# Attention value and denominator matmuls packed by output partitions, epilogue with a shorter chain, and layer-norm tail in two fused Vector steps

A Trainium2 kernel in raw Bass for eight cores, reviewed for correctness before it was run.

## The reference

~~~python
import jax, jax.numpy as jnp
from jax import lax
import numpy as np
D_MODEL = 1024
BATCH = 8
SEQ = 2048
DEPTH = 1
HEAD_DIM = 64
A_HEADS = 8
A_KV_HEADS = 2
B_HEADS = 8
B_KV_HEADS = 2
A_WIDTH = A_HEADS * HEAD_DIM
A_KV_WIDTH = A_KV_HEADS * HEAD_DIM
B_WIDTH = B_HEADS * HEAD_DIM
B_KV_WIDTH = B_KV_HEADS * HEAD_DIM
WINDOW = 128
BLOCK = 128
GRID_W = 64
ROPE_THETA = 10000.0
QK_EPS = 1e-6
LN_EPS = 1e-5
DN_ALPHA = (2.0 * DEPTH) ** 0.25
DN_BETA = (8.0 * DEPTH) ** -0.25
IN_SPLITS = (A_WIDTH, A_KV_WIDTH, A_KV_WIDTH, A_WIDTH,
             B_WIDTH, B_KV_WIDTH, B_KV_WIDTH, B_WIDTH,
             D_MODEL, D_MODEL)
IN_WIDTH = sum(IN_SPLITS)
IN_OFFSETS = tuple(int(v) for v in np.cumsum(IN_SPLITS)[:-1])
V_COLUMNS = (2, 6)
kernel_name = "hybrid_gated_window_axial_gqa_deepnorm"
def layer_norm(x, g, b):
    xf = x.astype(jnp.float32)
    mu = jnp.mean(xf, axis=-1, keepdims=True)
    var = jnp.mean(jnp.square(xf - mu), axis=-1, keepdims=True)
    y = (xf - mu) * lax.rsqrt(var + LN_EPS) * g.astype(jnp.float32) + b.astype(jnp.float32)
    return y.astype(x.dtype)
def rms_norm_heads(t, g):
    tf = t.astype(jnp.float32)
    y = tf * lax.rsqrt(jnp.mean(jnp.square(tf), axis=-1, keepdims=True) + QK_EPS) * g.astype(jnp.float32)
    return y.astype(t.dtype)
def axial_rope(t, row_idx, col_idx):
    half = HEAD_DIM // 2
    axis_pairs = half // 2
    freqs = ROPE_THETA ** (-jnp.arange(axis_pairs, dtype=jnp.float32) / axis_pairs)
    ang = jnp.concatenate([row_idx[:, None] * freqs, col_idx[:, None] * freqs], axis=-1)
    cos = jnp.cos(ang)[None, :, None, :]
    sin = jnp.sin(ang)[None, :, None, :]
    tf = t.astype(jnp.float32)
    t1, t2 = tf[..., :half], tf[..., half:]
    out = jnp.concatenate([t1 * cos - t2 * sin, t2 * cos + t1 * sin], axis=-1)
    return out.astype(t.dtype)
def windowed_sink_attention(q, k, v, sink):
    bsz, seq, _, dh = q.shape
    nblk = seq // BLOCK
    grp = A_HEADS // A_KV_HEADS
    qb = q.reshape(bsz, nblk, BLOCK, A_KV_HEADS, grp, dh)
    def band(t):
        tb = t.reshape(bsz, nblk, BLOCK, A_KV_HEADS, dh)
        tp = jnp.pad(tb, ((0, 0), (1, 1), (0, 0), (0, 0), (0, 0)))
        return jnp.concatenate([tp[:, :-2], tp[:, 1:-1], tp[:, 2:]], axis=2)
    kw, vw = band(k), band(v)
    s = jnp.einsum('bnqkgd,bnskd->bnkgqs', qb, kw).astype(jnp.float32) * (dh ** -0.5)
    blk = jnp.arange(nblk)
    q_pos = blk[:, None] * BLOCK + jnp.arange(BLOCK)[None, :]
    k_pos = (blk[:, None] - 1) * BLOCK + jnp.arange(3 * BLOCK)[None, :]
    dist = jnp.abs(q_pos[:, :, None] - k_pos[:, None, :])
    valid = (dist <= WINDOW) & (k_pos[:, None, :] >= 0) & (k_pos[:, None, :] < seq)
    slopes = jnp.exp2(-8.0 * (jnp.arange(A_HEADS, dtype=jnp.float32) + 1.0) / A_HEADS)
    slopes = slopes.reshape(A_KV_HEADS, grp)[None, None, :, :, None, None]
    s = s - slopes * dist.astype(jnp.float32)[None, :, None, None, :, :]
    s = jnp.where(valid[None, :, None, None, :, :], s, -jnp.inf)
    sink_l = sink.astype(jnp.float32).reshape(A_KV_HEADS, grp)[None, None, :, :, None, None]
    m = jnp.maximum(jnp.max(s, axis=-1, keepdims=True), sink_l)
    p = jnp.exp(s - m)
    denom = jnp.sum(p, axis=-1, keepdims=True) + jnp.exp(sink_l - m)
    p = (p / denom).astype(v.dtype)
    out = jnp.einsum('bnkgqs,bnskd->bnqkgd', p, vw)
    return out.reshape(bsz, seq, A_HEADS * dh)
def blockwise_global_attention(q, k, v):
    bsz, seq, _, dh = q.shape
    nblk = seq // BLOCK
    grp = B_HEADS // B_KV_HEADS
    qb = q.reshape(bsz, nblk, BLOCK, B_KV_HEADS, grp, dh).transpose(1, 0, 2, 3, 4, 5)
    scale = dh ** -0.5
    def one_block(q_blk):
        s = jnp.einsum('bqkgd,bskd->bkgqs', q_blk, k).astype(jnp.float32) * scale
        p = jax.nn.softmax(s, axis=-1).astype(v.dtype)
        return jnp.einsum('bkgqs,bskd->bqkgd', p, v)
    out = lax.map(one_block, qb)
    return out.transpose(1, 0, 2, 3, 4, 5).reshape(bsz, seq, B_HEADS * dh)
def hybrid_layer(x, w_in, b_gate, sink_a, qnorm_b, knorm_b, w_proj_a, w_proj_b, w_out, ln_g, ln_b,
                 row_idx, col_idx):
    bsz, seq, _ = x.shape
    h = x @ w_in
    qa, ka, va, za, qb, kb, vb, zb, ga, gb = jnp.split(h, IN_OFFSETS, axis=-1)
    ya = windowed_sink_attention(qa.reshape(bsz, seq, A_HEADS, HEAD_DIM),
                                 ka.reshape(bsz, seq, A_KV_HEADS, HEAD_DIM),
                                 va.reshape(bsz, seq, A_KV_HEADS, HEAD_DIM), sink_a)
    ya = (ya * jax.nn.silu(za)) @ w_proj_a
    qh = axial_rope(rms_norm_heads(qb.reshape(bsz, seq, B_HEADS, HEAD_DIM), qnorm_b), row_idx, col_idx)
    kh = axial_rope(rms_norm_heads(kb.reshape(bsz, seq, B_KV_HEADS, HEAD_DIM), knorm_b), row_idx, col_idx)
    yb = blockwise_global_attention(qh, kh, vb.reshape(bsz, seq, B_KV_HEADS, HEAD_DIM))
    yb = (yb * jax.nn.silu(zb)) @ w_proj_b
    gate_a = jax.nn.sigmoid(ga + b_gate[:D_MODEL])
    gate_b = jax.nn.sigmoid(gb + b_gate[D_MODEL:])
    y = (gate_a * ya + gate_b * yb) @ w_out
    return layer_norm(DN_ALPHA * x + y, ln_g, ln_b)
def setup_inputs(seed: int = 0) -> dict:
    key = jax.random.key(seed)
    ks = jax.random.split(key, 12)
    x = jax.random.normal(ks[0], (BATCH, SEQ, D_MODEL), jnp.float32)
    col_scale = jnp.concatenate([
        jnp.full((w,), DN_BETA if i in V_COLUMNS else 1.0, jnp.float32)
        for i, w in enumerate(IN_SPLITS)])
    w_in = jax.random.normal(ks[1], (DEPTH, D_MODEL, IN_WIDTH), jnp.float32) * (D_MODEL ** -0.5) * col_scale
    b_gate = 0.02 * jax.random.normal(ks[2], (DEPTH, 2 * D_MODEL), jnp.float32)
    sink_a = 0.5 * jax.random.normal(ks[3], (DEPTH, A_HEADS), jnp.float32)
    qnorm_b = 1.0 + 0.02 * jax.random.normal(ks[4], (DEPTH, HEAD_DIM), jnp.float32)
    knorm_b = 1.0 + 0.02 * jax.random.normal(ks[5], (DEPTH, HEAD_DIM), jnp.float32)
    w_proj_a = jax.random.normal(ks[6], (DEPTH, A_WIDTH, D_MODEL), jnp.float32) * (A_WIDTH ** -0.5) * DN_BETA
    w_proj_b = jax.random.normal(ks[7], (DEPTH, B_WIDTH, D_MODEL), jnp.float32) * (B_WIDTH ** -0.5) * DN_BETA
    w_out = jax.random.normal(ks[8], (DEPTH, D_MODEL, D_MODEL), jnp.float32) * (D_MODEL ** -0.5) * DN_BETA
    ln_g = 1.0 + 0.02 * jax.random.normal(ks[9], (DEPTH, D_MODEL), jnp.float32)
    ln_b = 0.02 * jax.random.normal(ks[10], (DEPTH, D_MODEL), jnp.float32)
    return {"x": x, "w_in": w_in, "b_gate": b_gate, "sink_a": sink_a, "qnorm_b": qnorm_b,
            "knorm_b": knorm_b, "w_proj_a": w_proj_a, "w_proj_b": w_proj_b, "w_out": w_out,
            "ln_g": ln_g, "ln_b": ln_b}
def reference(x, w_in, b_gate, sink_a, qnorm_b, knorm_b, w_proj_a, w_proj_b, w_out, ln_g, ln_b):
    seq = x.shape[1]
    rows = seq // GRID_W
    grid_r, grid_c = jnp.meshgrid(jnp.arange(rows), jnp.arange(GRID_W), indexing='ij')
    row_idx = grid_r.reshape(-1).astype(jnp.float32)
    col_idx = grid_c.reshape(-1).astype(jnp.float32)
    h = x
    for layer in range(DEPTH):
        h = hybrid_layer(h, w_in[layer], b_gate[layer], sink_a[layer], qnorm_b[layer], knorm_b[layer],
                         w_proj_a[layer], w_proj_b[layer], w_out[layer], ln_g[layer], ln_b[layer],
                         row_idx, col_idx)
    return h
~~~

## The kernel before

This version passed the check below.

Parts that the change does not touch are left out, as marked.

~~~python
import contextlib
import numpy as np
import concourse.bass as bass
import concourse.mybir as mybir
from concourse.bass_utils import run_bass_kernel_spmd
F32 = mybir.dt.float32
BF16 = mybir.dt.bfloat16
F32R = mybir.dt.float32r
AF = mybir.ActivationFunctionType
ALU = mybir.AluOpType
SEQ = 2048
DM = 1024
QK_EPS = 1e-6
LN_EPS = 1e-5
DN_ALPHA = 2.0 ** 0.25
ENGS = ("pe", "act", "dve", "pool", "sp")
DMA_POOL = {"sp": 12, "pool": 12, "act": 4}
class Op:
    __slots__ = ("idx", "eng", "fn", "dma", "deps", "signal", "cnt", "pos", "dsem", "dval")
    def __init__(self, idx, eng, fn, dma):
        self.idx = idx
        self.eng = eng
# ... lines 23 to 30 left out
class Sched:
    def __init__(self, nc):
# ... lines 33 to 36 left out
        self.rd_dma = {}
    def op(self, eng, fn, reads=(), writes=(), dma=False):
        o = Op(len(self.ops), eng, fn, dma)
        deps = set()
# ... lines 41 to 71 left out
    def emit(self, es):
# ... lines 73 to 93 left out
        esem = {e: es.enter_context(nc.semaphore(f"es_{e}")) for e in ("pe", "act", "dve", "pool")}
        dsems = {q: [es.enter_context(nc.semaphore(f"ds_{q}{i}")) for i in range(n)]
# ... lines 96 to 144 left out
        def _(eng):
            run_stream("dve", eng)
        @block.gpsimd
        def _(eng):
            run_stream("pool", eng)
def build_program():
    nc = bass.Bass("TRN2", target_bir_lowering=False)
    d_xT = nc.dram_tensor("xT", [4, 128, 4096], F32, kind="ExternalInput").ap()
    d_x = nc.dram_tensor("x", [SEQ, DM], F32, kind="ExternalInput").ap()
    d_ws = nc.dram_tensor("ws", [128, 8192], F32, kind="ExternalInput").ap()
    d_wg = nc.dram_tensor("wg", [7, 128, 4096], F32, kind="ExternalInput").ap()
    d_wpa = nc.dram_tensor("wpa", [128, 4096], F32, kind="ExternalInput").ap()
    d_wpb = nc.dram_tensor("wpb", [128, 4096], F32, kind="ExternalInput").ap()
    d_wo = nc.dram_tensor("wo", [128, 8192], F32, kind="ExternalInput").ap()
    d_cvec = nc.dram_tensor("cvec", [128, 20], F32, kind="ExternalInput").ap()
    d_gqk = nc.dram_tensor("gqk", [128, 128], F32, kind="ExternalInput").ap()
    d_lng = nc.dram_tensor("lng", [128, DM], F32, kind="ExternalInput").ap()
    d_lnb = nc.dram_tensor("lnb", [128, DM], F32, kind="ExternalInput").ap()
    d_cs = nc.dram_tensor("cs", [128, 1024], F32, kind="ExternalInput").ap()
    d_bias = nc.dram_tensor("biasA", [128, 8 * 384], F32, kind="ExternalInput").ap()
    d_ident = nc.dram_tensor("ident", [128, 128], F32, kind="ExternalInput").ap()
    d_den = [nc.dram_tensor(f"den{i}", [1024], F32, kind="Internal").ap() for i in range(3)]
    d_out = nc.dram_tensor("out", [SEQ, DM], F32, kind="ExternalOutput").ap()
    with contextlib.ExitStack() as es:
        def sb(name, shape, dt):
            return es.enter_context(nc.sbuf_tensor(name, shape, dt))
        XT = sb("XT", [128, 4, 8, 512], BF16)
        SZR = sb("SZ", [128, 4096], F32)
        QB = sb("QB", [128, 4, 4, 512], BF16)
        KB = sb("KB", [128, SEQ], BF16)
        VX = sb("VX", [128, 16, 384], BF16)
        WROT = sb("WROT", [128, 2, 8, 512], BF16)
        WR = sb("WR", [128, 8192], F32)
        PT = sb("PT", [128, 4, 2, 512], BF16)
        G = sb("G", [128, 3, 512], F32)
        E = sb("E", [128, 3, 2, 512], F32)
        R = sb("R", [128, 2, 512], F32)
        D = sb("D", [128, 3, 8], F32)
        QA = sb("QA", [128, 2, 4, 512], BF16)
        KA = sb("KA", [128, SEQ], BF16)
        BIASC = sb("BIASC", [128, 8, 768], BF16)
        T = sb("T", [128, 4096], F32)
        LNG = sb("LNG", [128, DM], F32)
        LNB = sb("LNB", [128, DM], F32)
        CV = sb("CV", [128, 20], F32)
        CVH = sb("CVH", [128, 16], F32)
        ESINK = sb("ESINK", [128, 4], F32)
        IDENT = sb("IDENT", [128, 128], BF16)
        GQK = sb("GQK", [128, 128], F32)
        SS = sb("SS", [128, 2, 10], F32)
        RS = sb("RS", [128, 2, 10], F32)
        STT = sb("STT", [128, 2, 12], F32)
        MV = sb("MV", [128, 2, 2], F32)
        SM = sb("SM", [128, 2, 4], F32)
        NHALF = sb("NHALF", [128, 1], F32)
        SCR = sb("SCR", [128, 12], F32)
        PS = es.enter_context(nc.psum_tensor("PS", [128, 8, 512], F32))
        PSF = PS[:].rearrange("p b f -> p (b f)")
        WS = SZR[:].bitcast(BF16).rearrange("p (k c) -> p k c", k=8)
        SZ = SZR[:].bitcast(BF16).rearrange("p (n c t) -> p n c t", n=2, c=8)
        TAB = T[:, 0:4096].rearrange("p (a t d) -> p a t d", a=4, t=16)
        MT = T[:, 0:2048].bitcast(BF16).rearrange("p (c t) -> p c t", c=8)
        XB = [T[:, 2048 + 1024 * i:3072 + 1024 * i] for i in range(2)]
        QBF = QB[:].rearrange("p n c t -> p n (c t)").bitcast(F32)
        QAF = QA[:].rearrange("p n c t -> p n (c t)").bitcast(F32)
        XB += [QBF[:, i, :] for i in range(3)] + [QAF[:, i, :] for i in range(2)]
        WPA = WR[:, 0:2048].bitcast(BF16).rearrange("p (c o) -> p c o", c=4)
        WPB = WR[:, 2048:4096].bitcast(BF16).rearrange("p (c o) -> p c o", c=4)
        WO = WR[:, 4096:8192].bitcast(BF16).rearrange("p (c o) -> p c o", c=8)
        CS = WR[:, 0:1024].rearrange("p (a t d) -> p a t d", a=2, t=16)
        SQ = [WR[:, 1024 + 640 * i:1664 + 640 * i] for i in range(2)]
        RA = [WR[:, 2304 + 640 * i:2944 + 640 * i] for i in range(2)]
        RB = [WR[:, 3584 + 640 * i:4224 + 640 * i] for i in range(2)]
        RC = [WR[:, 4864 + 640 * i:5504 + 640 * i] for i in range(2)]
        QO = [WR[:, 6144 + 320 * i:6464 + 320 * i].bitcast(BF16) for i in range(2)]
        RG_SZ, RG_W, RG_T = ("RG", "SZ"), ("RG", "W"), ("RG", "T")
        RG_Q0, RG_Q1 = ("RG", "Q0"), ("RG", "Q1")
        RG_B = [("RG", "B", n) for n in range(4)]
        RG_B0, RG_B1, RG_B2 = RG_B[0:3]
        RG_Q = [RG_Q0, RG_Q1]
        s = Sched(nc)
        def pk(b, h=None):
            return [("PS", b, 0), ("PS", b, 1)] if h is None else [("PS", b, h)]
        def mm(out, lhsT, rhs, start, stop, reads, writes, skip=False):
            s.op("pe", lambda e: e.matmul(out, lhsT=lhsT, rhs=rhs, start=start, stop=stop, skip_group_check=skip),
                 reads=reads, writes=writes)
        def act(out, in_, func, reads, writes, bias=None, scale=None):
            kw = {}
            if bias is not None:
# ... lines 234 to 236 left out
            s.op("act", lambda e: e.activation(out=out, in_=in_, func=func, **kw), reads=reads, writes=writes)
        def tt(eng, out, in0, in1, op, reads, writes):
            s.op(eng, lambda e: e.tensor_tensor(out=out, in0=in0, in1=in1, op=op), reads=reads, writes=writes)
        def stt(out, in0, scalar, in1, op0, op1, reads, writes):
            s.op("dve", lambda e: e.scalar_tensor_tensor(out=out, in0=in0, scalar=scalar, in1=in1, op0=op0, op1=op1),
                 reads=reads, writes=writes)
        def dma(eng, out, in_, reads, writes):
            s.op(eng, lambda e: e.dma_start(out=out, in_=in_), reads=reads, writes=writes, dma=True)
        sw_n = [0]
        def switch(rg):
            k = sw_n[0]
            sw_n[0] += 1
            s.op("dve", lambda e: e.memset(SCR[:, k:k + 1], 0.0), writes=[rg])
        def load_ws(kc, after=()):
            dma("pool", WS[:, kc, :], d_ws[:, kc * 1024:(kc + 1) * 1024], [RG_SZ] + list(after), [("WS", kc)])
        def load_xt(n, k0, k1, after=()):
            dma("pool", XT[:, n, k0:k1, :], d_xT[n, :, k0 * 512:k1 * 512].rearrange("p (k t) -> p k t", t=512),
                list(after), [("XT", n, k) for k in range(k0, k1)])
        def wg_piece(g, slot, q):
            dma("pool", WROT[:, slot, 2 * q:2 * q + 2, :],
                d_wg[g, :, q * 1024:(q + 1) * 1024].rearrange("p (k c) -> p k c", c=512), [], [("W", slot, q)])
        bg = []
        def background(fn, tag=None):
            bg.append((tag, fn))
        def flush(tag):
            k = max([i for i, b_ in enumerate(bg) if b_[0] == tag], default=-1)
            for _ in range(k + 1):
                bg.pop(0)[1]()
        def load_wg(i):
            for q in range(4):
                background((lambda q: lambda: wg_piece(seq[i], i % 2, q))(q), ("WG", i))
        dma("sp", CV[:], d_cvec, [], [("CV",)])
        dma("sp", CS, d_cs.rearrange("p (a t d) -> p a t d", a=2, t=16), [RG_W], [("CS",)])
        dma("sp", GQK[:], d_gqk, [], [("GQK",)])
        load_ws(0)
        load_xt(0, 0, 2)
        load_ws(1)
        load_ws(2)
        load_xt(0, 2, 4)
        s.op("pool", lambda e: e.memset(VX[:, :, 64:128], 1.0), writes=[("VX1", 0)])
        s.op("pool", lambda e: e.memset(VX[:, :, 256:320], 1.0), writes=[("VX1", 1)])
        s.op("pool", lambda e: e.memset(NHALF[:], -0.5), writes=[("NHALF",)])
        load_ws(3, [("WS", 0)])
        load_ws(4, [("WS", 0)])
        load_xt(0, 4, 6, [("WS", 1)])
        load_ws(5, [("WS", 2)])
        load_ws(6, [("XT", 0, 2)])
        load_xt(0, 6, 8, [("WS", 3)])
        load_ws(7, [("WS", 4)])
        dma("pool", IDENT[:], d_ident, [], [("IDENT",)])
        load_xt(1, 0, 4, [("WS", 5)])
        load_xt(1, 4, 8, [("WS", 6)])
        act(ESINK[:], CV[:, 16:20], AF.Exp, reads=[("CV",)], writes=[("ESINK",)])
        s.op("dve", lambda e: e.tensor_scalar_mul(out=CVH[:], in0=CV[:, 0:16], scalar1=0.5),
             reads=[("CV",)], writes=[("CVH",)])
        for qk in range(2):
            for hf in range(2):
                g_own = GQK[:, 64 * qk + 32 * hf:64 * qk + 32 * hf + 32].unsqueeze(1).to_broadcast([128, 16, 32])
                tt("dve", TAB[:, qk, :, 32 * hf:32 * hf + 32], CS[:, 0], g_own, ALU.mult,
                   [("GQK",), ("CS",), RG_T, RG_W], [("TAB", qk, hf)])
                stt(TAB[:, 2 + qk, :, 32 * hf:32 * hf + 32], CS[:, 1], 1.0 if hf == 0 else -1.0, g_own,
                    ALU.mult, ALU.mult, [("GQK",), ("CS",), RG_T, RG_W], [("TAB", 2 + qk, hf)])
        KTAB = [("TAB", a, h) for a in range(4) for h in range(2)]
        def s_part(t, kc, bk, part):
            n, tt_ = t // 4, t % 4
            xs = XT[:, n, kc, tt_ * 128:(tt_ + 1) * 128]
            rd = [("XT", n, kc), ("WS", kc), RG_SZ]
            if part == 0:
                mm(PS[:, bk, 0:512], xs, WS[:, kc, 0:512], kc == 0, kc == 7, rd, pk(bk))
            elif part == 1:
                mm(PS[:, bk + 1, 0:384], xs, WS[:, kc, 512:896], kc == 0, kc == 7, rd, pk(bk + 1))
            else:
                mm(PS[:, bk + 1, 384:512], WS[:, kc, 896:1024], xs, kc == 0, kc == 7, rd, pk(bk + 1))
        def s_mm(t, bk):
            for part in (1, 2, 0) if t > 3 else (1, 0):
                for kc in range(8):
                    s_part(t, kc, bk, part)
        def ka_first(kc):
            mm(PS[:, 4, :], WS[:, kc, 896:1024], XT[:, 0, kc, :], kc == 0, kc == 7,
               [("XT", 0, kc), ("WS", kc), RG_SZ], pk(4))
        def s_copy(t, bk):
            vdst = VX[:, t, :].rearrange("p (g s d) -> p g s d", g=2, s=3)[:, :, 0:3:2, :]
            vsrc = PS[:, bk + 1, 128:384].rearrange("p (g s d) -> p g s d", g=2, s=2)
            act(vdst, vsrc, AF.Copy, pk(bk + 1), [("V", t)])
            if t > 3:
                act(KA[:, t * 128:(t + 1) * 128], PS[:, bk + 1, 384:512], AF.Copy, pk(bk + 1), [("KA", t)])
        def s_rope(t, bk):
            i = t % 2
            pq = PSF[:, bk * 512:bk * 512 + 640]
            for qk, lo, nh in ((0, 0, 8), (1, 512, 2)):
                for a, dst, kd in ((0, RA[i], "RA"), (2, RB[i], "RB")):
                    tab = TAB[:, a + qk, t, :].unsqueeze(1).to_broadcast([128, nh, 64])
                    tt("dve", dst[:, lo:lo + nh * 64].rearrange("p (h d) -> p h d", d=64),
                       pq[:, lo:lo + nh * 64].rearrange("p (h d) -> p h d", d=64), tab, ALU.mult,
                       pk(bk + qk) + KTAB + [RG_W, RG_T], [(kd, i, qk)])
            act(SQ[i], pq, AF.Square, pk(bk) + pk(bk + 1) + [RG_W], [("SQ", i)], scale=0.125)
            ra = RA[i].rearrange("p (h s d) -> p h s d", s=2, d=32)
            rb = RB[i].rearrange("p (h s d) -> p h s d", s=2, d=32)
            rc = RC[i].rearrange("p (h s d) -> p h s d", s=2, d=32)
            for hf in range(2):
                tt("pool", rc[:, :, hf, :], ra[:, :, hf, :], rb[:, :, 1 - hf, :], ALU.add,
                   [("RA", i, 0), ("RA", i, 1), ("RB", i, 0), ("RB", i, 1), RG_W], [("RC", i, hf)])
        def s_stat(t):
            i = t % 2
            s.op("dve", lambda e: e.tensor_reduce(out=SS[:, i, :], in_=SQ[i].rearrange("p (h d) -> p h d", d=64),
                                                  axis=mybir.AxisListType.X, op=ALU.add),
                 reads=[("SQ", i), RG_W], writes=[("SS", i)])
            act(RS[:, i, :], SS[:, i, :], AF.Ln, [("SS", i)], [("RS", i)], bias=QK_EPS, scale=1.0)
            act(RS[:, i, :], RS[:, i, :], AF.Exp, [("RS", i)], [("RS", i)], scale=-0.5)
        def s_final(t):
            i = t % 2
            tt("dve", QO[i].rearrange("p (h d) -> p h d", d=64), RC[i].rearrange("p (h d) -> p h d", d=64),
               RS[:, i, :].unsqueeze(2).to_broadcast([128, 10, 64]), ALU.mult,
               [("RC", i, 0), ("RC", i, 1), ("RS", i), RG_W], [("QO", i)])
        def s_tr(t, bk):
            i = t % 2
            ptr = PSF[:, bk * 512:bk * 512 + 320].bitcast(BF16)
# ... lines 354 to 388 left out
        def ensure(tags):
            while any(t_ not in done for t_ in tags):
                assert pump(1) == 1, tags
        def wx_mms(wv, wkeys, f0, n, rg):
            def one(kc):
                def go(bank):
                    mm(PS[:, bank, :], wv[:, kc, f0:f0 + 128], XT[:, n, kc, :], kc == 0, kc == 7,
                       [wkeys(kc), ("XT", n, kc)] + rg, pk(bank))
                return go
            return [one(kc) for kc in range(8)]
        def q_wrot(gi, f, n):
            mms = wx_mms(WROT[:, gi % 2], lambda kc: ("W", gi % 2, kc // 2), f * 128, n, [])
            def first(bank):
                flush(("WG", gi))
                first_mm(bank)
            first_mm = mms[0]
            mms[0] = first
            return mms
        def add_qa(slot, c, n, after=None):
            def fin(bank):
                s.op("dve", lambda e: e.tensor_copy(out=QA[:, n % 2, c, :], in_=PS[:, bank, :]),
                     reads=pk(bank) + [RG_Q[n % 2]], writes=[("QA", c, n % 2)])
                if after is not None:
                    after()
            fill.append((("QA", c, n), q_wrot(slot, c, n), fin))
        g_rr = [0]
        def next_g():
            g_rr[0] += 1
            return (g_rr[0] - 1) % 3
        def add_z(slot, m, c, n, after=None):
            ch = 4 * m + c
            def fin(bank):
                gi = next_g()
                act(G[:, gi, :], PS[:, bank, :], AF.Tanh, pk(bank), [("G", gi)], scale=0.5)
                stt(SZ[:, n % 2, ch, :], G[:, gi, :], 1.0, PS[:, bank, :], ALU.add, ALU.mult,
                    pk(bank) + [("G", gi), RG_SZ], [("SZ", ch, n % 2)])
                if after is not None:
                    after()
            fill.append((("Z", ch, n), q_wrot(slot, c, n), fin))
        def add_p3(slot, o, n, after=None):
            gs = {}
            def fin_gate(w):
                def fin(bank):
                    gs[w] = next_g()
                    act(G[:, gs[w], :], PS[:, bank, :], AF.Tanh, pk(bank) + [("CVH",)], [("G", gs[w])],
                        bias=CVH[:, 8 * w + o:8 * w + o + 1], scale=0.5)
                    if w == 1 and after is not None:
                        after()
                return fin
            def fin_proj(w):
                def fin(bank):
                    gi = gs[w]
                    stt(G[:, gi, :], G[:, gi, :], 1.0, PS[:, bank, :], ALU.add, ALU.mult, pk(bank) + [("G", gi)], [("G", gi)])
                    if w == 1:
                        tt("pool", MT[:, o, :], G[:, gs[0], :], G[:, gs[1], :], ALU.add,
                           [("G", gs[0]), ("G", gs[1]), RG_T], [("MT", o)])
                return fin
            def proj_mms(w):
                wv, kw = (WPA, "WPA") if w == 0 else (WPB, "WPB")
                def one(kc):
                    def go(bank):
                        mm(PS[:, bank, :], wv[:, kc, o * 128:(o + 1) * 128], SZ[:, n % 2, 4 * w + kc, :],
                           kc == 0, kc == 3, [(kw, kc), ("SZ", 4 * w + kc, n % 2), RG_W, RG_SZ], pk(bank))
                    return go
                return [one(kc) for kc in range(4)]
            for w in range(2):
                fill.append((("GT", w, o, n), q_wrot(slot, 2 * w + o % 2, n), fin_gate(w)))
            for w in range(2):
                fill.append((("PJ", w, o, n), proj_mms(w), fin_proj(w)))
        now = [0]
        due = {}
        def later(k, fn):
            due.setdefault(now[0] + k, []).append(fn)
        def tick():
# ... lines 463 to 468 left out
        def xslot(t):
            return t % 3 if t < 9 else t - 6 if t < 12 else t - 12 if t < 15 else 6
        def xrg(t):
            return {2: RG_B0, 3: RG_B1, 4: RG_B2, 5: RG_Q0, 6: RG_Q1}.get(xslot(t), RG_T)
        x_next = {0: 3, 1: 4, 2: 5, 3: 6, 4: 7, 5: 8, 6: 12, 7: 13, 8: 14}
        def load_x(t):
            i = xslot(t)
            dma("sp", XB[i], d_x[t * 128:(t + 1) * 128, :], [xrg(t)], xb_keys(i))
        def add_wo(t):
            i, st, rg = xslot(t), t % 2, xrg(t)
            xb = XB[i]
            def mms(h):
                def one(kc):
                    def go(bank):
                        mm(PS[:, bank, :], MT[:, kc, (t % 4) * 128:(t % 4 + 1) * 128], WO[:, kc, h * 512:(h + 1) * 512],
                           kc == 0, kc == 7, [("MT", kc), ("WO", kc), RG_W, RG_T], pk(bank))
                    return go
                return [one(kc) for kc in range(8)]
            def fin(h):
                def go(bank):
                    xh = xb[:, h * 512:(h + 1) * 512]
                    stt(xh, xh, 4.0 * DN_ALPHA, PS[:, bank, :], ALU.mult, ALU.add,
                        pk(bank) + [("XB", i, h), rg], [("XB", i, h)])
                    s.op("dve", lambda e: e.bn_stats(out=STT[:, st, 6 * h:6 * h + 6], in_=xh),
                         reads=[("XB", i, h), rg], writes=[("STT", st, h)])
                    if h == 1:
                        stats()
                return go
            def stats():
                s.op("dve", lambda e: e.bn_aggr(out=MV[:, st, :], in_=STT[:, st, :]),
                     reads=[("STT", st, 0), ("STT", st, 1)], writes=[("MV", st)])
                s.op("dve", lambda e: e.tensor_scalar_add(out=SM[:, st, 0:1], in0=MV[:, st, 1:2], scalar1=16.0 * LN_EPS),
                     reads=[("MV", st)], writes=[("SM", st, 0)])
                s.op("dve", lambda e: e.tensor_scalar_mul(out=SM[:, st, 1:2], in0=MV[:, st, 0:1], scalar1=-1.0),
                     reads=[("MV", st)], writes=[("SM", st, 1)])
                tt("pool", SM[:, st, 2:3], SM[:, st, 0:1], NHALF[:], ALU.pow, [("SM", st, 0), ("NHALF",)], [("SM", st, 2)])
                tt("pool", SM[:, st, 3:4], SM[:, st, 1:2], SM[:, st, 2:3], ALU.mult, [("SM", st, 1), ("SM", st, 2)],
                   [("SM", st, 3)])
                if t < 12:
                    later(2, norm)
                elif t < 15:
                    later(1, norm)
                else:
                    norm()
            def part(lo, hi):
                ks = [("XB", i, h) for h in range(lo, hi)]
                return slice(512 * lo, 512 * hi), ks
            def scale(lo, hi):
                sl, ks = part(lo, hi)
                act(xb[:, sl], xb[:, sl], AF.Identity, ks + [("SM", st, 2), ("SM", st, 3), rg], ks,
                    bias=SM[:, st, 3:4], scale=SM[:, st, 2:3])
            def affine(eng, tab, key, op, lo, hi):
                sl, ks = part(lo, hi)
                tt(eng, xb[:, sl], xb[:, sl], tab[:, sl], op, ks + [key, rg], ks)
            def send(lo, hi):
                sl, ks = part(lo, hi)
                dma("sp", d_out[t * 128:(t + 1) * 128, sl], xb[:, sl], ks + [rg], [])
            def norm():
                if t < 15:
                    scale(0, 2)
                    later(1, gain)
                else:
                    scale(0, 1)
                    scale(1, 2)
                    affine("dve", LNG, ("LNG",), ALU.mult, 0, 1)
                    affine("pool", LNG, ("LNG",), ALU.mult, 1, 2)
                    affine("dve", LNB, ("LNB",), ALU.add, 0, 1)
                    send(0, 1)
                    affine("dve", LNB, ("LNB",), ALU.add, 1, 2)
                    send(1, 2)
            def gain():
                affine("pool", LNG, ("LNG",), ALU.mult, 0, 2)
                later(2, back)
            def back():
                if t < 12:
                    affine("dve", LNB, ("LNB",), ALU.add, 0, 2)
                    later(1, store)
                else:
                    affine("dve", LNB, ("LNB",), ALU.add, 0, 1)
                    affine("pool", LNB, ("LNB",), ALU.add, 1, 2)
                    store()
            def store():
                send(0, 2)
                if t in x_next:
                    later(2, lambda: load_x(x_next[t]))
            for h in range(2):
                fill.append((("WO", t, h), mms(h), fin(h)))
        biasv = d_bias.rearrange("p (h q) -> p h q", h=8)
        def load_bias():
            for r in range(2):
                dma("pool", BIASC[:, :, r * 384:(r + 1) * 384], biasv, [], [("BIAS", r)])
        def load_wp():
            for w_, d_, k_, n in ((WPA, d_wpa, "WPA", 4), (WPB, d_wpb, "WPB", 4), (WO, d_wo, "WO", 8)):
                for q in range(n):
                    background((lambda w_, d_, k_, q: lambda: dma(
                        "pool", w_[:, q, :], d_[:, q * 1024:(q + 1) * 1024], [RG_W], [(k_, q)]))(w_, d_, k_, q), ("WP",))
        def s_post(p):
            if p < 16:
# ... lines 567 to 573 left out
        def group():
            i = seq_n[0]
            seq_n[0] += 1
            def after():
                if i + 2 < len(seq):
                    load_wg(i + 2)
            return seq[i], i, after
        def add_qas(ns):
            g, slot, after = group()
            assert g == 0
            for n in ns:
# ... lines 585 to 626 left out
        s_post(16)
        switch(RG_SZ)
        add_zs(1, [0, 1])
        add_qas([0, 1])
# ... lines 631 to 637 left out
        XBK, YBK = 4, 5
        st_n = [0]
        it_n = [0]
        class Step:
            def __init__(self, it, kind, c, Q, idx, last):
                self.it, self.kind, self.c, self.Q, self.idx, self.last = it, kind, c, Q, idx, last
                k = st_n[0]
                st_n[0] += 1
                self.pair = 2 * (k % 2)
                self.slot = k % 4
                if kind == "B":
                    self.parts = [(idx, 0, 512)]
                else:
                    b = 4 * Q
                    ps = [[(b - 1, 0, 128), (b + 2, 128, 512)], [(b, 0, 256), (b + 3, 256, 512)],
                          [(b + 1, 0, 384), (b + 4, 384, 512)]][idx]
                    self.parts = [p_ for p_ in ps if 0 <= p_[0] < 16]
                self.lo, self.hi = self.parts[0][1], self.parts[-1][2]
            def scores(self):
                Q, c = self.Q, self.c
                for j, a, b in self.parts:
                    for h in range(2):
                        rows = slice(64 * h, 64 * h + 64)
                        js = slice(j * 128, (j + 1) * 128)
                        if self.kind == "B":
                            lh, rh = KB[rows, js], QB[rows, Q, c, a:b]
                            rd = [("KB", j), RG_B[Q]] + [("QB", t) for t in range(4 * Q, 4 * Q + 4)]
                        else:
                            lh, rh = KA[rows, js], QA[rows, Q % 2, c, a:b]
                            rd = [("KA", j), ("QA", c, Q % 2), RG_Q[Q % 2]]
                        mm(PS[:, self.pair + h, a:b], lh, rh, True, True, rd, pk(self.pair + h))
            def exp(self):
                lo, hi, p_ = self.lo, self.hi, self.pair
                pt = PT[:, self.slot, :, lo:hi]
                act(pt, PS[:, p_:p_ + 2, lo:hi], AF.Exp, pk(p_) + pk(p_ + 1), [("PT", self.slot)], scale=0.125)
                if self.kind == "A":
                    b0 = (2 - self.idx) * 128
                    tt("dve", pt, pt, BIASC[:, 2 * self.c:2 * self.c + 2, b0 + lo:b0 + hi], ALU.mult,
                       [("PT", self.slot), ("BIAS", 0), ("BIAS", 1)], [("PT", self.slot)])
            def pv(self, h):
                vb = 0 if self.kind == "A" else 192
                first = True
                for j, a, b in self.parts:
                    lh = VX[:, j, vb + 64 * h:vb + 64 * h + 128]
                    if self.kind == "B":
                        sta, sto = self.idx == 0, self.last
                    else:
                        sta, sto = self.idx == 0 and first, True
                    mm(PS[:, XBK + h, a:b], lh, PT[:, self.slot, h, a:b], sta, sto,
                       [("V", j), ("VX1", 0), ("VX1", 1), ("PT", self.slot)], pk(XBK + h), skip=self.kind == "A")
                    first = False
        def epilogue(kind, c, Q):
            k, kr = it_n[0] % 3, it_n[0] % 2
            it_n[0] += 1
            ch = (0 if kind == "A" else 4) + c
            ensure([("Z", ch, Q)])
            sz, zk = SZ[:, Q % 2, ch, :], ("SZ", ch, Q % 2)
            for h in range(2):
                s.op("dve", (lambda h: lambda e: e.tensor_copy(out=E[:, k, h, :], in_=PS[:, XBK + h, :]))(h),
                     reads=pk(XBK + h), writes=[("E", k, h)])
            for h in range(2):
                dma("sp", D[64 * h:64 * h + 64, k, :],
                    E[64 - 64 * h:65 - 64 * h, k, h, :].rearrange("o (p c) -> o p c", c=8), [("E", k, h)], [("D", k, h)])
            def rec():
                kd = [("D", k, 0), ("D", k, 1)]
                if kind == "A":
                    s.op("dve", lambda e: e.tensor_scalar(out=D[:, k, :], in0=D[:, k, :], scalar1=ESINK[:, c:c + 1],
                                                          scalar2=None, op0=ALU.add), reads=kd + [("ESINK",)], writes=kd)
                s.op("dve", lambda e: e.reciprocal(out=D[:, k, :], in_=D[:, k, :]), reads=kd, writes=kd)
                dma("sp", d_den[k].rearrange("(p c) -> p c", c=8), D[:, k, :], kd, [("DEN", k)])
            def spread():
                for h in range(2):
                    dma("sp", R[64 * h:64 * h + 64, kr, :],
                        d_den[k][512 * h:512 * h + 512].unsqueeze(0).to_broadcast([64, 512]), [("DEN", k)], [("R", kr, h)])
            def gate():
                tt("pool", R[:, kr, :], R[:, kr, :], sz, ALU.mult, [("R", kr, 0), ("R", kr, 1), zk, RG_SZ],
                   [("R", kr, 0), ("R", kr, 1)])
            def final():
                for h in range(2):
                    rows = slice(64 * h, 64 * h + 64)
                    tt("dve", sz[rows], E[rows, k, h, :], R[rows, kr, :], ALU.mult,
                       [("E", k, h), ("R", kr, h), RG_SZ], [zk])
                final_done.add((ch, Q))
            later(3, rec)
            later(4, spread)
            later(6, gate)
            later(7, final)
        def make(its):
            steps = []
            for kind, c, Q in its:
                n = 16 if kind == "B" else 3
                for i in range(n):
                    steps.append(Step(None, kind, c, Q, i, i == n - 1))
            return steps
        def batches(steps):
            out, i = [], 0
            while i < len(steps):
                if steps[i].kind == "B":
                    out.append(steps[i:i + 2])
                    i += 2
                else:
                    out.append(steps[i:i + 1])
                    i += 1
            return out
        windows = [[("B", 0, 0), ("B", 1, 0), ("B", 2, 0), ("A", 0, 0), ("A", 1, 0), ("A", 2, 0), ("A", 3, 0), ("B", 3, 0)]]
        for Q in range(1, 4):
            windows.append([(kd, c, Q) for c in range(4) for kd in "AB"])
        all_b = [(w, bt) for w, its in enumerate(windows) for bt in batches(make(its))]
        def weight(bt):
            return 1.4 if bt[0].kind == "A" else 1.0
        left_b = [sum(weight(bt) for w, bt in all_b if w == k) for k in range(4)]
        def start_batch(bt):
            for st in bt:
                if st.kind == "A":
                    ensure([("QA", st.c, st.Q)])
            for st in bt:
                st.scores()
            for st in bt:
# ... lines 756 to 762 left out
        def window_fill(w):
# ... lines 764 to 777 left out
            if w < 3:
                k = len(fill)
                add_zs(1, [w + 1])
                add_zs(0, [w + 1])
                z = fill[k:]
                del fill[k:]
                fill.extend(z[0:3])
                add_wo(4 * n)
                fill.extend(z[3:6])
                add_wo(4 * n + 1)
                fill.extend(z[6:8])
            else:
                add_wo(4 * n)
                add_wo(4 * n + 1)
        def ln_loads():
            background(lambda: dma("sp", LNG[:], d_lng, [], [("LNG",)]))
            background(lambda: dma("sp", LNB[:], d_lnb, [], [("LNB",)]))
            for t in range(2):
                background((lambda t: lambda: load_x(t))(t))
        start_batch(all_b[0][1])
        load_wp()
        ln_loads()
        carry = 0.0
        for i, (w, bt) in enumerate(all_b):
            if i + 1 < len(all_b):
                start_batch(all_b[i + 1][1])
            for h in range(2):
                for st in bt:
                    st.pv(h)
            if bt[-1].last:
                epilogue(bt[-1].kind, bt[-1].c, bt[-1].Q)
            rem = sum(len(f[1]) for f in fill) + (len(cur[0][1]) - cur[0][4] if cur[0] is not None else 0)
            share = rem * weight(bt) / left_b[w] + carry
            n_mm = int(share)
            carry = share - n_mm
            pump(n_mm)
            left_b[w] -= weight(bt)
            tick()
            if i + 1 < len(all_b) and all_b[i + 1][0] != w:
                flush(("WP",))
                window_fill(w + 1)
# ... lines 819 to 831 left out
def _pair_idx(base):
    idx = []
    for c in range(4):
        idx += list(range(base + 64 * c, base + 64 * c + 64))
        idx += list(range(base + 64 * (4 + c), base + 64 * (4 + c) + 64))
    return idx
def _cols(base, n):
# ... lines 839 to 861 left out
_CACHE = {}
def kernel(x, w_in, b_gate, sink_a, qnorm_b, knorm_b, w_proj_a, w_proj_b, w_out, ln_g, ln_b):
    x = np.asarray(x, dtype=np.float32)
    w = np.asarray(w_in, dtype=np.float32)[0]
    QA_, KA_, VA_, ZA_, QB_, KB_, VB_, ZB_, GA_, GB_ = 0, 512, 640, 768, 1280, 1792, 1920, 2048, 2560, 3584
# ... lines 867 to 901 left out
~~~

## The change

The ones columns leave the V tile, so each value matmul produces only 64 useful rows and the two heads of a pair share one PSUM bank on separate partition halves. Denominators come from a 32-column ones matmul that alternates between two quadrants per head and is issued in bursts of up to four steps, with PT deepened to six slots. The epilogue multiplies by the gate straight out of PSUM, adds the two partial denominators, and finishes with one 128-partition multiply. The layer norm becomes two scalar_tensor_tensor passes, `(x - mean) * g` and `x * rstd + b`, which takes work off ScalarE and GpSimd.

~~~diff
--- before.py
+++ after.py
@@ -171,16 +171,17 @@
         XT = sb("XT", [128, 4, 8, 512], BF16)
         SZR = sb("SZ", [128, 4096], F32)
         QB = sb("QB", [128, 4, 4, 512], BF16)
         KB = sb("KB", [128, SEQ], BF16)
-        VX = sb("VX", [128, 16, 384], BF16)
+        VX = sb("VX", [128, 16, 256], BF16)
+        ONES = sb("ONES", [128, 32], BF16)
         WROT = sb("WROT", [128, 2, 8, 512], BF16)
         WR = sb("WR", [128, 8192], F32)
-        PT = sb("PT", [128, 4, 2, 512], BF16)
-        G = sb("G", [128, 3, 512], F32)
-        E = sb("E", [128, 3, 2, 512], F32)
-        R = sb("R", [128, 2, 512], F32)
-        D = sb("D", [128, 3, 8], F32)
+        PT = sb("PT", [128, 6, 2, 512], BF16)
+        G = sb("G", [128, 5, 512], F32)
+        O = sb("O", [128, 3, 512], F32)
+        R = sb("R", [128, 3, 512], F32)
+        D = sb("D", [128, 3, 2, 8], F32)
         QA = sb("QA", [128, 2, 4, 512], BF16)
         KA = sb("KA", [128, SEQ], BF16)
         BIASC = sb("BIASC", [128, 8, 768], BF16)
         T = sb("T", [128, 4096], F32)
@@ -272,10 +273,9 @@
         load_xt(0, 0, 2)
         load_ws(1)
         load_ws(2)
         load_xt(0, 2, 4)
-        s.op("pool", lambda e: e.memset(VX[:, :, 64:128], 1.0), writes=[("VX1", 0)])
-        s.op("pool", lambda e: e.memset(VX[:, :, 256:320], 1.0), writes=[("VX1", 1)])
+        s.op("pool", lambda e: e.memset(ONES[:], 1.0), writes=[("ONES",)])
         s.op("pool", lambda e: e.memset(NHALF[:], -0.5), writes=[("NHALF",)])
         load_ws(3, [("WS", 0)])
         load_ws(4, [("WS", 0)])
         load_xt(0, 4, 6, [("WS", 1)])
@@ -314,11 +314,9 @@
         def ka_first(kc):
             mm(PS[:, 4, :], WS[:, kc, 896:1024], XT[:, 0, kc, :], kc == 0, kc == 7,
                [("XT", 0, kc), ("WS", kc), RG_SZ], pk(4))
         def s_copy(t, bk):
-            vdst = VX[:, t, :].rearrange("p (g s d) -> p g s d", g=2, s=3)[:, :, 0:3:2, :]
-            vsrc = PS[:, bk + 1, 128:384].rearrange("p (g s d) -> p g s d", g=2, s=2)
-            act(vdst, vsrc, AF.Copy, pk(bk + 1), [("V", t)])
+            act(VX[:, t, :], PS[:, bk + 1, 128:384], AF.Copy, pk(bk + 1), [("V", t)])
             if t > 3:
                 act(KA[:, t * 128:(t + 1) * 128], PS[:, bk + 1, 384:512], AF.Copy, pk(bk + 1), [("KA", t)])
         def s_rope(t, bk):
             i = t % 2
@@ -413,9 +411,9 @@
             fill.append((("QA", c, n), q_wrot(slot, c, n), fin))
         g_rr = [0]
         def next_g():
             g_rr[0] += 1
-            return (g_rr[0] - 1) % 3
+            return (g_rr[0] - 1) % 5
         def add_z(slot, m, c, n, after=None):
             ch = 4 * m + c
             def fin(bank):
                 gi = next_g()
@@ -439,9 +437,9 @@
                 def fin(bank):
                     gi = gs[w]
                     stt(G[:, gi, :], G[:, gi, :], 1.0, PS[:, bank, :], ALU.add, ALU.mult, pk(bank) + [("G", gi)], [("G", gi)])
                     if w == 1:
-                        tt("pool", MT[:, o, :], G[:, gs[0], :], G[:, gs[1], :], ALU.add,
+                        tt("dve", MT[:, o, :], G[:, gs[0], :], G[:, gs[1], :], ALU.add,
                            [("G", gs[0]), ("G", gs[1]), RG_T], [("MT", o)])
                 return fin
             def proj_mms(w):
                 wv, kw = (WPA, "WPA") if w == 0 else (WPB, "WPB")
@@ -498,13 +496,13 @@
                 s.op("dve", lambda e: e.bn_aggr(out=MV[:, st, :], in_=STT[:, st, :]),
                      reads=[("STT", st, 0), ("STT", st, 1)], writes=[("MV", st)])
                 s.op("dve", lambda e: e.tensor_scalar_add(out=SM[:, st, 0:1], in0=MV[:, st, 1:2], scalar1=16.0 * LN_EPS),
                      reads=[("MV", st)], writes=[("SM", st, 0)])
-                s.op("dve", lambda e: e.tensor_scalar_mul(out=SM[:, st, 1:2], in0=MV[:, st, 0:1], scalar1=-1.0),
-                     reads=[("MV", st)], writes=[("SM", st, 1)])
-                tt("pool", SM[:, st, 2:3], SM[:, st, 0:1], NHALF[:], ALU.pow, [("SM", st, 0), ("NHALF",)], [("SM", st, 2)])
-                tt("pool", SM[:, st, 3:4], SM[:, st, 1:2], SM[:, st, 2:3], ALU.mult, [("SM", st, 1), ("SM", st, 2)],
-                   [("SM", st, 3)])
+                tt("pool", SM[:, st, 1:2], SM[:, st, 0:1], NHALF[:], ALU.pow, [("SM", st, 0), ("NHALF",)], [("SM", st, 1)])
+                if t == 15:
+                    s.op("dve", lambda e: e.tensor_scalar(out=SM[:, st, 2:3], in0=MV[:, st, 0:1], scalar1=SM[:, st, 1:2],
+                                                          scalar2=-1.0, op0=ALU.mult, op1=ALU.mult),
+                         reads=[("MV", st), ("SM", st, 1)], writes=[("SM", st, 2)])
                 if t < 12:
                     later(2, norm)
                 elif t < 15:
                     later(1, norm)
@@ -512,43 +510,38 @@
                     norm()
             def part(lo, hi):
                 ks = [("XB", i, h) for h in range(lo, hi)]
                 return slice(512 * lo, 512 * hi), ks
-            def scale(lo, hi):
+            def gain(lo, hi):
                 sl, ks = part(lo, hi)
-                act(xb[:, sl], xb[:, sl], AF.Identity, ks + [("SM", st, 2), ("SM", st, 3), rg], ks,
-                    bias=SM[:, st, 3:4], scale=SM[:, st, 2:3])
+                stt(xb[:, sl], xb[:, sl], MV[:, st, 0:1], LNG[:, sl], ALU.subtract, ALU.mult,
+                    ks + [("MV", st), ("LNG",), rg], ks)
+            def back(lo, hi):
+                sl, ks = part(lo, hi)
+                stt(xb[:, sl], xb[:, sl], SM[:, st, 1:2], LNB[:, sl], ALU.mult, ALU.add,
+                    ks + [("SM", st, 1), ("LNB",), rg], ks)
             def affine(eng, tab, key, op, lo, hi):
                 sl, ks = part(lo, hi)
                 tt(eng, xb[:, sl], xb[:, sl], tab[:, sl], op, ks + [key, rg], ks)
             def send(lo, hi):
                 sl, ks = part(lo, hi)
                 dma("sp", d_out[t * 128:(t + 1) * 128, sl], xb[:, sl], ks + [rg], [])
             def norm():
                 if t < 15:
-                    scale(0, 2)
-                    later(1, gain)
+                    gain(0, 2)
+                    later(1, store)
                 else:
-                    scale(0, 1)
-                    scale(1, 2)
-                    affine("dve", LNG, ("LNG",), ALU.mult, 0, 1)
-                    affine("pool", LNG, ("LNG",), ALU.mult, 1, 2)
-                    affine("dve", LNB, ("LNB",), ALU.add, 0, 1)
+                    gain(0, 1)
+                    sl, ks = part(1, 2)
+                    act(xb[:, sl], xb[:, sl], AF.Identity, ks + [("SM", st, 1), ("SM", st, 2), rg], ks,
+                        bias=SM[:, st, 2:3], scale=SM[:, st, 1:2])
+                    back(0, 1)
                     send(0, 1)
+                    affine("dve", LNG, ("LNG",), ALU.mult, 1, 2)
                     affine("dve", LNB, ("LNB",), ALU.add, 1, 2)
                     send(1, 2)
-            def gain():
-                affine("pool", LNG, ("LNG",), ALU.mult, 0, 2)
-                later(2, back)
-            def back():
-                if t < 12:
-                    affine("dve", LNB, ("LNB",), ALU.add, 0, 2)
-                    later(1, store)
-                else:
-                    affine("dve", LNB, ("LNB",), ALU.add, 0, 1)
-                    affine("pool", LNB, ("LNB",), ALU.add, 1, 2)
-                    store()
             def store():
+                back(0, 2)
                 send(0, 2)
                 if t in x_next:
                     later(2, lambda: load_x(x_next[t]))
             for h in range(2):
@@ -643,9 +636,9 @@
                 self.it, self.kind, self.c, self.Q, self.idx, self.last = it, kind, c, Q, idx, last
                 k = st_n[0]
                 st_n[0] += 1
                 self.pair = 2 * (k % 2)
-                self.slot = k % 4
+                self.slot = k % 6
                 if kind == "B":
                     self.parts = [(idx, 0, 512)]
                 else:
                     b = 4 * Q
@@ -673,55 +666,51 @@
                 if self.kind == "A":
                     b0 = (2 - self.idx) * 128
                     tt("dve", pt, pt, BIASC[:, 2 * self.c:2 * self.c + 2, b0 + lo:b0 + hi], ALU.mult,
                        [("PT", self.slot), ("BIAS", 0), ("BIAS", 1)], [("PT", self.slot)])
-            def pv(self, h):
-                vb = 0 if self.kind == "A" else 192
-                first = True
-                for j, a, b in self.parts:
-                    lh = VX[:, j, vb + 64 * h:vb + 64 * h + 128]
-                    if self.kind == "B":
-                        sta, sto = self.idx == 0, self.last
-                    else:
-                        sta, sto = self.idx == 0 and first, True
-                    mm(PS[:, XBK + h, a:b], lh, PT[:, self.slot, h, a:b], sta, sto,
-                       [("V", j), ("VX1", 0), ("VX1", 1), ("PT", self.slot)], pk(XBK + h), skip=self.kind == "A")
-                    first = False
+            def pv(self):
+                vb = 0 if self.kind == "A" else 128
+                for n_, (j, a, b) in enumerate(self.parts):
+                    for h in range(2):
+                        rows = slice(64 * h, 64 * h + 64)
+                        if self.kind == "B":
+                            sta, sto = self.idx == 0, self.last
+                        else:
+                            sta, sto = self.idx == 0 and n_ == 0, True
+                        mm(PS[rows, XBK, a:b], VX[:, j, vb + 64 * h:vb + 64 * h + 64], PT[:, self.slot, h, a:b], sta, sto,
+                           [("V", j), ("PT", self.slot)], pk(XBK, h), skip=True)
+            def ones(self):
+                lo, hi = self.lo, self.hi
+                for h in range(2):
+                    q = 2 * h + self.idx % 2
+                    mm(PS[32 * q:32 * q + 32, YBK, lo:hi], ONES[:], PT[:, self.slot, h, lo:hi], self.idx < 2, True,
+                       [("ONES",), ("PT", self.slot)], pk(YBK, h), skip=True)
         def epilogue(kind, c, Q):
-            k, kr = it_n[0] % 3, it_n[0] % 2
+            k = it_n[0] % 3
             it_n[0] += 1
             ch = (0 if kind == "A" else 4) + c
             ensure([("Z", ch, Q)])
             sz, zk = SZ[:, Q % 2, ch, :], ("SZ", ch, Q % 2)
-            for h in range(2):
-                s.op("dve", (lambda h: lambda e: e.tensor_copy(out=E[:, k, h, :], in_=PS[:, XBK + h, :]))(h),
-                     reads=pk(XBK + h), writes=[("E", k, h)])
-            for h in range(2):
-                dma("sp", D[64 * h:64 * h + 64, k, :],
-                    E[64 - 64 * h:65 - 64 * h, k, h, :].rearrange("o (p c) -> o p c", c=8), [("E", k, h)], [("D", k, h)])
+            tt("dve", O[:, k, :], PS[:, XBK, :], sz, ALU.mult, pk(XBK) + [zk, RG_SZ], [("O", k)])
+            act(R[:, k, :], PS[:, YBK, :], AF.Copy, pk(YBK), [("R", k, 0), ("R", k, 1)])
+            for i_ in range(2):
+                dma("sp", D[:, k, i_, :], R[32 * i_:32 * i_ + 65:64, k, :].rearrange("h (p c) -> h p c", c=8),
+                    [("R", k, 0), ("R", k, 1)], [("D", k, i_)])
             def rec():
                 kd = [("D", k, 0), ("D", k, 1)]
-                if kind == "A":
-                    s.op("dve", lambda e: e.tensor_scalar(out=D[:, k, :], in0=D[:, k, :], scalar1=ESINK[:, c:c + 1],
-                                                          scalar2=None, op0=ALU.add), reads=kd + [("ESINK",)], writes=kd)
-                s.op("dve", lambda e: e.reciprocal(out=D[:, k, :], in_=D[:, k, :]), reads=kd, writes=kd)
-                dma("sp", d_den[k].rearrange("(p c) -> p c", c=8), D[:, k, :], kd, [("DEN", k)])
+                d0, d1 = D[:, k, 0, :], D[:, k, 1, :]
+                stt(d0, d0, ESINK[:, c:c + 1] if kind == "A" else 0.0, d1, ALU.add, ALU.add, kd + [("ESINK",)], kd)
+                s.op("dve", lambda e: e.reciprocal(out=d0, in_=d0), reads=kd, writes=kd)
+                dma("sp", d_den[k].rearrange("(p c) -> p c", c=8), d0, kd, [("DEN", k)])
             def spread():
                 for h in range(2):
-                    dma("sp", R[64 * h:64 * h + 64, kr, :],
-                        d_den[k][512 * h:512 * h + 512].unsqueeze(0).to_broadcast([64, 512]), [("DEN", k)], [("R", kr, h)])
-            def gate():
-                tt("pool", R[:, kr, :], R[:, kr, :], sz, ALU.mult, [("R", kr, 0), ("R", kr, 1), zk, RG_SZ],
-                   [("R", kr, 0), ("R", kr, 1)])
+                    dma("sp", R[64 * h:64 * h + 64, k, :],
+                        d_den[k][512 * h:512 * h + 512].unsqueeze(0).to_broadcast([64, 512]), [("DEN", k)], [("R", k, h)])
             def final():
-                for h in range(2):
-                    rows = slice(64 * h, 64 * h + 64)
-                    tt("dve", sz[rows], E[rows, k, h, :], R[rows, kr, :], ALU.mult,
-                       [("E", k, h), ("R", kr, h), RG_SZ], [zk])
+                tt("dve", sz, O[:, k, :], R[:, k, :], ALU.mult, [("O", k), ("R", k, 0), ("R", k, 1), RG_SZ], [zk])
                 final_done.add((ch, Q))
             later(3, rec)
             later(4, spread)
-            later(6, gate)
             later(7, final)
         def make(its):
             steps = []
             for kind, c, Q in its:
@@ -797,14 +786,19 @@
         start_batch(all_b[0][1])
         load_wp()
         ln_loads()
         carry = 0.0
+        owed = []
         for i, (w, bt) in enumerate(all_b):
             if i + 1 < len(all_b):
                 start_batch(all_b[i + 1][1])
-            for h in range(2):
-                for st in bt:
-                    st.pv(h)
+            for st in bt:
+                st.pv()
+            owed.extend(bt)
+            if len(owed) == 4 or bt[-1].last:
+                for st in owed:
+                    st.ones()
+                owed.clear()
             if bt[-1].last:
                 epilogue(bt[-1].kind, bt[-1].c, bt[-1].Q)
             rem = sum(len(f[1]) for f in fill) + (len(cur[0][1]) - cur[0][4] if cur[0] is not None else 0)
             share = rem * weight(bt) / left_b[w] + carry
~~~

## The check

The check is the build for the chip, then a run in the instruction-level simulator with its race detector on. The run must end, and the outputs must be finite and agree with the reference within bounds. The ways it can end:

A. it passes
B. a data race: two accesses to the same memory (SBUF, PSUM or DRAM) that nothing orders, a PSUM bank conflict among them
C. a semaphore race: a wait that different increments can meet, or an increment or clear that is not ordered with a wait and can change what the wait sees
D. deadlock or hang: instructions wait on each other for ever, whether the build finds the cycle, the simulator stops, or the run times out
E. NaN or inf turns up in an output or on the way
F. wrong values: finite, but they differ from the reference by more than the check allows
G. a read of memory that was never written or still holds another tile's data, or an access out of bounds
H. the build refuses the kernel: no space, an operand or instruction that the hardware rules do not allow, or a check of the builder such as low-precision accumulation
I. the chip stops the program with an error

## The review, before the run

**PSUM bank 4 (XBK).** Head 0 writes partitions 0-63 and head 1 writes 64-127. Both issue a start matmul at `self.idx == 0`. The Trainium skill's PSUM page says a start clears the bank only on the quadrants written, so head 1's start leaves head 0's bits alone. For kind A with Q=0, step 0 writes columns 128:512 only. Its start clears the whole bank row, so step 1 overwrites 0:128. The old code relied on this too. The epilogue reads `pk(XBK)`, both keys, so the next item's PV waits for it on either half.

**PSUM bank 5 (YBK).** The quadrant is `q = 2 * h + self.idx % 2`, with start when `idx < 2`, so each quadrant gets exactly one start.
- B: 8 even and 8 odd steps, all 0:512.
- A, Q=0: quadrants 0 and 2 get 128:512, then 0:512 from step 2. Quadrants 1 and 3 get 0:512.
- A, Q=3: step 2 covers 0:384, and step 0 already filled 0:512.

Every partition and column that the ACT copy reads is written. `pk(YBK, h)` covers both quadrants of a head.

**PT slots.** Ones matmuls lag PV. In B, when steps s+4 and s+5 are started, `owed` holds s and s+1 while s+2 and s+3 are current. That is six live slots for `k % 6`. The flush at `len(owed) == 4` comes before s+6 is emitted. A items owe at most three steps and flush at `last`, so nothing crosses an item.

**O, R, D (three slots).** R is now live from the epilogue to `later(7, final)`. The closest reuse is in window 0, where A items are three ticks apart, so a slot returns after nine ticks. Chain on R: ACT write, two D loads, `rec`, DEN store, spread, final. Each link has a key. The scratch `d_den[k]` follows the same chain.

**Denominator layout.** `R[32 * i_:32 * i_ + 65:64]` picks rows 0,64 then 32,96, which are the even and odd sums of both heads. They land at partition 64h+p, which matches ESINK and the DRAM order that `spread` reads. `(d0 + sink) + d1` is right.

**V layout.** `vsrc` was already A0, A1, B0, B1, so a flat 256-column copy with `vb` 0/128 agrees.

**SZ.** The gate is read at the epilogue after `ensure([("Z", ch, Q)])`. `final` still writes at +7.

**Layer norm.** The algebra holds, including the t=15 split with bias -mean*rstd. MV and SM have two slots (`t % 2`) and are read at norm and one tick later. Two consecutive tiles are 32 matmuls, against roughly 7 to 10 pumped per loop tick, so `store` at +3 precedes the stats of t+2. The tail loop is not shown; a higher rate of matmuls per tick there could break this. LNG and LNB are queued ahead of `load_x(0)`, so they are emitted before first use.

**Space.** The changed tiles go from 43104 to 43264 bytes per partition. The total is about 212484 against about 212,800 (about 208 KiB). It fits, with roughly 300 bytes left before padding.

**Engines.** DVE inputs start in the same quadrant. Only one input is in PSUM. GpSimd touches no PSUM. Dependencies point only backwards in program order, so no cycle arises.

**Least trust.** Two builder questions remain.
- `PS[32 * q:32 * q + 32, YBK, lo:hi]` puts a matmul output at partition 96 without an explicit tile position. The skill's TensorE page lists 96 as a legal start.
- The D load pairs a [128, 8] destination with a [2, 64, 8] source stepping 64 partitions. The old code already paired [64, 8] with [1, 64, 8], so exact shape equality is not required. The source's partition step is in its leading dim.

Neither is closed by a line shown, but both are consistent with the rules.

Chances: A 63%, B 4%, C 1%, D 2%, E 2%, F 9%, G 2%, H 16%, I 1%.

Forecast: A.

## The result

The version passed the check. It also gave the right result on a Trainium2 chip.

## Which parts matter

Each of these was run through the same check:

- the change without its part at lines 318 to 417 (from `vdst = VX[:, t, :].rearrange("p (g s d) -> p g s d", g=2, s=3)[:, :, 0`) of the kernel before: was refused by the build ("ValueError: Cannot solve for d in group ["g", "s", "d"]. input_dims = [["p"], ["g", "s", "d"]], input_shape = [128, 256], assignments = {"g": 2, "s": 3} /   line 885, in kernel: _CACHE["nc"] = build_program() /   line 594, in build_program: s_copy(0, sbk[0])")

## Why

**Two heads in one bank.** PV now writes `PS[rows, XBK, a:b]`, with head 0 on partitions 0-63 and head 1 on 64-127. Each head issues its own start at `self.idx == 0`. The Trainium skill's page "PSUM — Partial Sum Buffer" says a start clears the written-bits of the whole 2 KiB bank, but only on the 32-partition quadrants written. Head 1's start therefore leaves head 0's bits alone. Had both heads shared a quadrant, the second start would have cleared the first head's written-bits there as well (not run).

**Denominators.** `q = 2 * h + self.idx % 2` with the start flag `self.idx < 2` gives each of four quadrants exactly one start per item. For kind A at Q = 0, step 0 covers columns 128:512 of quadrants 0 and 2. Step 2 covers 0:512 without a start, so it overwrites 0:128, where the bits are clear, and adds on the rest. Keeping `self.idx == 0` as the start would have left quadrants 1 and 3 adding to the previous item's sums (not run).

**PT depth.** The ones matmuls come up to two batches late. In a B item, the exps of steps 4 and 5 are emitted before the ones of steps 0 to 3. Six consecutive steps are then live, and `self.slot = k % 6` gives them six slots. With the old `k % 4`, step 4 would overwrite step 0's slot in program order. The tracker would order that write correctly, yet the sums would be wrong (not run). The flush at `len(owed) == 4 or bt[-1].last` bounds the lag; 16 steps flush at 4, 8, 12 and 16, and an A item owes at most three.

**R depth.** R is now written in the epilogue and last read in `later(7, final)`. In window 0 the A items are three batches apart, so three slots return after nine ticks. The old `kr` ring of two would return after six, and the ACT copy would be emitted before the earlier `final` had read R (not run).

**Bank release.** The epilogue reads with `pk(XBK)` and `pk(YBK)`, both halves. The next item's matmuls write with `pk(XBK, h)` or `pk(YBK, h)`. Each half therefore waits for the read, and no race or bank collision was reported.

**Layout.** The columns of PSUM at `128:384` are already the four 64-wide V groups in order, so the flat copy matches `vb` of 0 or 128. `R[32 * i_:32 * i_ + 65:64, k, :]` picks rows 0 and 64, then 32 and 96. Flattened, each read gives 128 groups of 8, head by head, which is the order of D's partitions and of `d_den`. The build accepted the [2, 64, 8] source, and the values agree.

**The run with a part left out.** With the old `s_copy` kept, the build refused `{"g": 2, "s": 3}` on a 256-wide row, because 256 does not divide by 6. This shows that the copy and the new VX width must change together. The same part also reaches the `% 5` in `next_g`, and that run stopped before it could say anything about it.

**Not settled.** No run isolates the PT depth, the R depth, the start rule or the layer-norm tail. For t < 12 the last read of the reciprocal deviation in `SM` (column 2 before, column 1 now) moved from two ticks after the statistics to three, in a two-slot ring. The outputs agreed within the bounds of the check, but the margin cannot be counted from the lines printed.

## On a chip

The version also gave the right result on a Trainium2 chip, which covers the points a simulator might model loosely: written-bits per quadrant, an output at partition 96, and the DMA source stepping 64 partitions. This rests on the reported run; nothing shown gives its time or whether the change made it faster.

## The review in hindsight

The forecast of A was right. The deciding steps were the counts: "each quadrant gets exactly one start", "That is six live slots for `k % 6`", and "a slot returns after nine ticks" against `later(7, final)`. The review also marked the two builder questions, the output at partition 96 and the [128, 8] against [2, 64, 8] DMA, as not closed by any line shown. The build accepted both.

One step held on a margin that it did not state. The review set 32 matmuls against "roughly 7 to 10 pumped per loop tick" and concluded that `store` at +3 precedes the statistics of t+2. At ten per tick, three ticks issue 30, under the 32, so the margin is thin: it depends on where in a trip the statistics fall, and `ensure` can pump more. That place deserved a mention next to the builder questions under least trust.

## What to carry to other kernels

When a consumer is delayed to batch it, count the producers emitted from the oldest one it still has to read up to it, and check that the ring has at least that many slots; a tracker that follows program order does not protect a slot overwritten too early in that order. When accumulation groups that are open at once share a PSUM bank, check that each quadrant gets one start per round of accumulation, on the first matmul issued there, and that every column the reader takes is written. When a tile's width changes, change every view of it in the same step: here the old three-way split of a 256-wide row was refused at build.
